# Expert slots per pass reduced from 128 to 72 in the mixture-of-experts dispatch, with the overflow passes taking the rest

A Trainium2 kernel in raw Bass, reviewed for correctness before it was run.

## The reference

~~~python
import math
import jax, jax.numpy as jnp
from jax import lax
import numpy as np
D_MODEL = 1024
BATCH = 1
SEQ = 256
DEPTH = 2
N_META = 16
N_EVEN = (DEPTH + 1) // 2
N_ODD = DEPTH // 2
EPS = 1e-5
D_SSD = D_MODEL // 2
SSD_HEADDIM = 64
SSD_HEADS = D_SSD // SSD_HEADDIM
SSD_GROUPS = 2
SSD_STATE = 128
SSD_CONV = 5
SSD_CHUNK = 128
SSD_CONV_DIM = D_SSD + 2 * SSD_GROUPS * SSD_STATE
D_DIFF = D_MODEL // 2
DIFF_HEADDIM = 64
DIFF_HEADS = D_DIFF // (2 * DIFF_HEADDIM)
ROPE_THETA = 500000.0
ROPE_DIM = DIFF_HEADDIM // 4
Q_BLOCK = 128
IN_AB = D_SSD + SSD_CONV_DIM + 2 * SSD_HEADS + 3 * D_DIFF
D_HYENA = D_MODEL
HYENA_SHORT = 3
HYENA_BANDS = 16
HYENA_EMB = 2 * HYENA_BANDS + 1
HYENA_FILTER_WIDTH = 64
HYENA_SHIFT = 0.05
HYENA_TARGET = 1e-2
HYENA_FAST_DECAY = 0.3
HYENA_SLOW_DECAY = 1.5
D_FF = 2816
N_EXPERTS = 8
TOP_K = 2
D_FF_EXPERT = 3584
kernel_name = 'hybrid_ssd_diffattn_hyena_moe_encoder'
F32 = jnp.float32
def rmsnorm(x, w):
    xf = x.astype(F32)
    y = xf * lax.rsqrt(jnp.mean(xf * xf, axis=-1, keepdims=True) + EPS)
    return y.astype(x.dtype) * w.astype(x.dtype)
def conv_centred(x, w, b):
    K, C = w.shape
    y = lax.conv_general_dilated(x, w[:, None, :].astype(x.dtype), window_strides=(1,),
                                 padding=[(K // 2, K // 2)],
                                 dimension_numbers=('NWC', 'WIO', 'NWC'),
                                 feature_group_count=C)
    return y + b.astype(x.dtype)
def swiglu(x, wg, wu, wd):
    return (jax.nn.silu(x @ wg) * (x @ wu)) @ wd
def rotary_tables(T):
    pos = jnp.arange(T, dtype=F32)
    inv_freq = ROPE_THETA ** (-jnp.arange(0, ROPE_DIM, 2, dtype=F32) / ROPE_DIM)
    ang = pos[:, None] * inv_freq[None, :]
    return jnp.cos(ang), jnp.sin(ang)
def partial_rotary(x, cos, sin):
    half = ROPE_DIM // 2
    c = cos[:, None, None, :].astype(x.dtype)
    s = sin[:, None, None, :].astype(x.dtype)
    x1 = x[..., :half]
    x2 = x[..., half:ROPE_DIM]
    return jnp.concatenate([x1 * c - x2 * s, x2 * c + x1 * s, x[..., ROPE_DIM:]], axis=-1)
def ssd_chunked(xs, dt, A, bm, cm):
    b, L, _, _ = xs.shape
    c = L // SSD_CHUNK
    r = SSD_HEADS // SSD_GROUPS
    xdt = (xs.astype(F32) * dt[..., None]).reshape(b, c, SSD_CHUNK, SSD_GROUPS, r, SSD_HEADDIM)
    a = (dt * A).reshape(b, c, SSD_CHUNK, SSD_GROUPS, r)
    bc = bm.astype(F32).reshape(b, c, SSD_CHUNK, SSD_GROUPS, SSD_STATE)
    cc = cm.astype(F32).reshape(b, c, SSD_CHUNK, SSD_GROUPS, SSD_STATE)
    a_cs = jnp.cumsum(a, axis=2)
    a_t = jnp.moveaxis(a_cs, 2, -1)
    seg = a_t[..., :, None] - a_t[..., None, :]
    lower = jnp.tril(jnp.ones((SSD_CHUNK, SSD_CHUNK), dtype=bool))
    lmat = jnp.exp(jnp.where(lower, seg, -jnp.inf))
    cb = jnp.einsum('bcign,bcjgn->bcgij', cc, bc)
    y_diag = jnp.einsum('bcgrij,bcjgrp->bcigrp', cb[:, :, :, None] * lmat, xdt)
    decay_states = jnp.exp(a_cs[:, :, -1:] - a_cs)
    states = jnp.einsum('bcjgn,bcjgrp->bcgrpn', bc, xdt * decay_states[..., None])
    chunk_decay = jnp.exp(a_cs[:, :, -1])
    def step(h, inp):
        st, dec = inp
        return h * dec[..., None, None] + st, h
    _, prev = lax.scan(step, jnp.zeros_like(states[:, 0]),
                       (jnp.moveaxis(states, 1, 0), jnp.moveaxis(chunk_decay, 1, 0)))
    y_off = jnp.einsum('bcign,cbgrpn->bcigrp', cc, prev) * jnp.exp(a_cs)[..., None]
    return (y_diag + y_off).reshape(b, L, SSD_HEADS, SSD_HEADDIM).astype(xs.dtype)
def ssd_direction(xs, dt, A, bm, cm, reverse):
    T = xs.shape[1]
    pad = SSD_CHUNK - N_META
    if reverse:
        xs, dt, bm, cm = [jnp.flip(t, axis=1) for t in (xs, dt, bm, cm)]
        widths = (0, pad)
    else:
        widths = (pad, 0)
    padf = lambda t: jnp.pad(t, [(0, 0), widths] + [(0, 0)] * (t.ndim - 2))
    y = ssd_chunked(padf(xs), padf(dt), A, padf(bm), padf(cm))
    y = y[:, widths[0]:widths[0] + T]
    return jnp.flip(y, axis=1) if reverse else y
def ssd_mixer(z, xbc, dt_raw, conv_w, conv_b, a_log, dt_bias, d_skip, norm_w):
    b, T, _ = xbc.shape
    xbc = jax.nn.silu(conv_centred(xbc, conv_w, conv_b))
    gn = SSD_GROUPS * SSD_STATE
    xs = xbc[..., :D_SSD].reshape(b, T, SSD_HEADS, SSD_HEADDIM)
    bm = xbc[..., D_SSD:D_SSD + gn].reshape(b, T, SSD_GROUPS, SSD_STATE)
    cm = xbc[..., D_SSD + gn:].reshape(b, T, SSD_GROUPS, SSD_STATE)
    y = (d_skip[0] + d_skip[1]).astype(xs.dtype)[:, None] * xs
    for direction in range(2):
        sl = slice(direction * SSD_HEADS, (direction + 1) * SSD_HEADS)
        dt = jax.nn.softplus(dt_raw[..., sl].astype(F32) + dt_bias[direction].astype(F32))
        A = -jnp.exp(a_log[direction].astype(F32))
        y = y + ssd_direction(xs, dt, A, bm, cm, reverse=(direction == 1))
    y = y.reshape(b, T, D_SSD) * jax.nn.silu(z)
    yg = y.reshape(b, T, SSD_GROUPS, D_SSD // SSD_GROUPS)
    return rmsnorm(yg, norm_w.reshape(SSD_GROUPS, -1)).reshape(b, T, D_SSD)
def diff_attn_block(qb, k, v, lam):
    s = jnp.einsum('bqhmd,bkhmd->bhmqk', qb, k).astype(F32) * (DIFF_HEADDIM ** -0.5)
    p = jax.nn.softmax(s, axis=-1)
    a = p[:, :, 0] - lam * p[:, :, 1]
    return jnp.einsum('bhqk,bkhe->bqhe', a.astype(v.dtype), v)
def diff_attention(qkv, cos, sin, lam_params, subln_w, lambda_init):
    b, T, _ = qkv.shape
    H, d = DIFF_HEADS, DIFF_HEADDIM
    q = partial_rotary(qkv[..., :D_DIFF].reshape(b, T, H, 2, d), cos, sin)
    k = partial_rotary(qkv[..., D_DIFF:2 * D_DIFF].reshape(b, T, H, 2, d), cos, sin)
    v = qkv[..., 2 * D_DIFF:].reshape(b, T, H, 2 * d)
    lp = lam_params.astype(F32)
    lam = jnp.exp(jnp.sum(lp[0] * lp[1])) - jnp.exp(jnp.sum(lp[2] * lp[3])) + lambda_init
    block = lambda qb: diff_attn_block(qb, k, v, lam)
    o_meta = block(q[:, :N_META])
    n_blk = (T - N_META) // Q_BLOCK
    qr = jnp.moveaxis(q[:, N_META:].reshape(b, n_blk, Q_BLOCK, H, 2, d), 1, 0)
    o_real = lax.map(block, qr)
    o_real = jnp.moveaxis(o_real, 0, 1).reshape(b, T - N_META, H, 2 * d)
    o = jnp.concatenate([o_meta, o_real], axis=1)
    o = rmsnorm(o, subln_w) * (1.0 - lambda_init)
    return o.reshape(b, T, D_DIFF)
def hyena_filters(T, w1, b1, w2, b2, w3, b3, w4, freq):
    pos = jnp.arange(T, dtype=F32)
    t = pos / (T - 1)
    bands = jnp.linspace(1e-4, HYENA_BANDS - 1, HYENA_BANDS, dtype=F32)
    ang = (2.0 * math.pi * pos / T)[:, None] * bands[None, :]
    zpos = jnp.concatenate([t[:, None], jnp.cos(ang), -jnp.sin(ang)], axis=-1)
    fr = freq.astype(F32)
    h = jnp.sin(fr[0] * (zpos @ w1.astype(F32) + b1.astype(F32)))
    h = jnp.sin(fr[1] * (h @ w2.astype(F32) + b2.astype(F32)))
    h = jnp.sin(fr[2] * (h @ w3.astype(F32) + b3.astype(F32)))
    h = h @ w4.astype(F32)
    max_decay = math.log(HYENA_TARGET) / HYENA_FAST_DECAY
    min_decay = math.log(HYENA_TARGET) / HYENA_SLOW_DECAY
    deltas = jnp.abs(jnp.linspace(min_decay, max_decay, D_HYENA, dtype=F32))
    decay = jnp.exp(-t[:, None] * deltas[None, :]) + HYENA_SHIFT
    h = h * jnp.concatenate([decay, decay], axis=-1)
    hf, hb = h[:, :D_HYENA], h[:, D_HYENA:]
    k = jnp.concatenate([hf, jnp.zeros((1, D_HYENA), F32), hb[:0:-1]], axis=0)
    return k / jnp.sum(jnp.abs(k), axis=0, keepdims=True)
def hyena_mixer(u, w_in, b_in, conv_w, conv_b, f_w1, f_b1, f_w2, f_b2, f_w3, f_b3, f_w4,
                f_freq, skip, w_out, b_out):
    b, T, _ = u.shape
    p = conv_centred(u @ w_in + b_in, conv_w, conv_b)
    x0 = p[..., :D_HYENA]
    x1 = p[..., D_HYENA:2 * D_HYENA]
    v = p[..., 2 * D_HYENA:] * x1
    k = hyena_filters(T, f_w1, f_b1, f_w2, f_b2, f_w3, f_b3, f_w4, f_freq)
    fv = jnp.fft.rfft(v.astype(F32), n=2 * T, axis=1)
    fk = jnp.fft.rfft(k, n=2 * T, axis=0)
    y = jnp.fft.irfft(fv * fk[None], n=2 * T, axis=1)[:, :T]
    y = (y + v.astype(F32) * skip.astype(F32)).astype(u.dtype) * x0
    return y @ w_out + b_out
def moe_swiglu(x, router, wg, wu, wd):
    b, T, D = x.shape
    xt = x.reshape(b * T, D)
    logits = (xt @ router).astype(F32)
    top_v, top_i = lax.top_k(logits, TOP_K)
    wts = jax.nn.softmax(top_v, axis=-1)
    gates = jnp.sum(jax.nn.one_hot(top_i, N_EXPERTS, dtype=F32) * wts[..., None], axis=1)
    out = jnp.zeros_like(xt)
    for e in range(N_EXPERTS):
        ye = swiglu(xt, wg[e], wu[e], wd[e])
        out = out + ye * gates[:, e:e + 1].astype(xt.dtype)
    return out.reshape(b, T, D)
def setup_inputs(seed: int = 0) -> dict:
    key = jax.random.key(seed)
    keys = jax.random.split(key, 64)
    counter = [0]
    def nk():
        k = keys[counter[0]]
        counter[0] += 1
        return k
    def nrm(shape, scale):
        return jax.random.normal(nk(), shape, F32) * scale
    def gain(shape):
        return 1.0 + 0.01 * jax.random.normal(nk(), shape, F32)
    E, O, D = N_EVEN, N_ODD, D_MODEL
    a_log = jnp.log(jax.random.uniform(nk(), (E, 2, SSD_HEADS), F32, 1.0, 16.0))
    dt0 = jnp.exp(jax.random.uniform(nk(), (E, 2, SSD_HEADS), F32, math.log(1e-3), math.log(1e-1)))
    dt_bias = dt0 + jnp.log(-jnp.expm1(-dt0))
    return {
        'x': nrm((BATCH, SEQ, D), 1.0),
        'meta_tokens': nrm((N_META, D), 1.0),
        'norm_mix_even': gain((E, D)),
        'w_in_ab': nrm((E, D, IN_AB), D ** -0.5),
        'ssd_conv_w': nrm((E, SSD_CONV, SSD_CONV_DIM), SSD_CONV ** -0.5),
        'ssd_conv_b': nrm((E, SSD_CONV_DIM), 0.01),
        'ssd_a_log': a_log,
        'ssd_dt_bias': dt_bias,
        'ssd_d': gain((E, 2, SSD_HEADS)),
        'ssd_norm_w': gain((E, D_SSD)),
        'diff_lambda': nrm((E, 4, DIFF_HEADDIM), 0.1),
        'diff_subln_w': gain((E, 2 * DIFF_HEADDIM)),
        'w_out_ab': nrm((E, D_SSD + D_DIFF, D), (D_SSD + D_DIFF) ** -0.5),
        'norm_ffn_even': gain((E, D)),
        'ffn_w_gate': nrm((E, D, D_FF), D ** -0.5),
        'ffn_w_up': nrm((E, D, D_FF), D ** -0.5),
        'ffn_w_down': nrm((E, D_FF, D), D_FF ** -0.5),
        'norm_mix_odd': gain((O, D)),
        'hy_w_in': nrm((O, D, 3 * D_HYENA), D ** -0.5),
        'hy_b_in': nrm((O, 3 * D_HYENA), 0.01),
        'hy_conv_w': nrm((O, HYENA_SHORT, 3 * D_HYENA), HYENA_SHORT ** -0.5),
        'hy_conv_b': nrm((O, 3 * D_HYENA), 0.01),
        'hy_f_w1': nrm((O, HYENA_EMB, HYENA_FILTER_WIDTH), HYENA_EMB ** -0.5),
        'hy_f_b1': nrm((O, HYENA_FILTER_WIDTH), 0.02),
        'hy_f_w2': nrm((O, HYENA_FILTER_WIDTH, HYENA_FILTER_WIDTH), HYENA_FILTER_WIDTH ** -0.5),
        'hy_f_b2': nrm((O, HYENA_FILTER_WIDTH), 0.02),
        'hy_f_w3': nrm((O, HYENA_FILTER_WIDTH, HYENA_FILTER_WIDTH), HYENA_FILTER_WIDTH ** -0.5),
        'hy_f_b3': nrm((O, HYENA_FILTER_WIDTH), 0.02),
        'hy_f_w4': nrm((O, HYENA_FILTER_WIDTH, 2 * D_HYENA), HYENA_FILTER_WIDTH ** -0.5),
        'hy_f_freq': gain((O, 3, HYENA_FILTER_WIDTH)),
        'hy_skip': nrm((O, D_HYENA), 0.1),
        'hy_w_out': nrm((O, D_HYENA, D), D_HYENA ** -0.5),
        'hy_b_out': nrm((O, D), 0.01),
        'norm_ffn_odd': gain((O, D)),
        'moe_router': nrm((O, D, N_EXPERTS), D ** -0.5),
        'moe_w_gate': nrm((O, N_EXPERTS, D, D_FF_EXPERT), D ** -0.5),
        'moe_w_up': nrm((O, N_EXPERTS, D, D_FF_EXPERT), D ** -0.5),
        'moe_w_down': nrm((O, N_EXPERTS, D_FF_EXPERT, D), D_FF_EXPERT ** -0.5),
        'final_norm': gain((D,)),
    }
def reference(x, meta_tokens, norm_mix_even, w_in_ab, ssd_conv_w, ssd_conv_b, ssd_a_log,
              ssd_dt_bias, ssd_d, ssd_norm_w, diff_lambda, diff_subln_w, w_out_ab,
              norm_ffn_even, ffn_w_gate, ffn_w_up, ffn_w_down, norm_mix_odd, hy_w_in, hy_b_in,
              hy_conv_w, hy_conv_b, hy_f_w1, hy_f_b1, hy_f_w2, hy_f_b2, hy_f_w3, hy_f_b3,
              hy_f_w4, hy_f_freq, hy_skip, hy_w_out, hy_b_out, norm_ffn_odd, moe_router,
              moe_w_gate, moe_w_up, moe_w_down, final_norm):
    b = x.shape[0]
    meta = jnp.broadcast_to(meta_tokens[None].astype(x.dtype), (b, N_META, D_MODEL))
    h = jnp.concatenate([meta, x], axis=1)
    T = h.shape[1]
    cos, sin = rotary_tables(T)
    o0 = D_SSD
    o1 = o0 + SSD_CONV_DIM
    o2 = o1 + 2 * SSD_HEADS
    for layer in range(DEPTH):
        i = layer // 2
        if layer % 2 == 0:
            proj = rmsnorm(h, norm_mix_even[i]) @ w_in_ab[i]
            ssd_out = ssd_mixer(proj[..., :o0], proj[..., o0:o1], proj[..., o1:o2],
                                ssd_conv_w[i], ssd_conv_b[i], ssd_a_log[i], ssd_dt_bias[i],
                                ssd_d[i], ssd_norm_w[i])
            lambda_init = 0.8 - 0.6 * math.exp(-0.3 * layer)
            attn_out = diff_attention(proj[..., o2:], cos, sin, diff_lambda[i],
                                      diff_subln_w[i], lambda_init)
            h = h + jnp.concatenate([ssd_out, attn_out], axis=-1) @ w_out_ab[i]
            h = h + swiglu(rmsnorm(h, norm_ffn_even[i]), ffn_w_gate[i], ffn_w_up[i], ffn_w_down[i])
        else:
            h = h + hyena_mixer(rmsnorm(h, norm_mix_odd[i]), hy_w_in[i], hy_b_in[i],
                                hy_conv_w[i], hy_conv_b[i], hy_f_w1[i], hy_f_b1[i],
                                hy_f_w2[i], hy_f_b2[i], hy_f_w3[i], hy_f_b3[i], hy_f_w4[i],
                                hy_f_freq[i], hy_skip[i], hy_w_out[i], hy_b_out[i])
            h = h + moe_swiglu(rmsnorm(h, norm_ffn_odd[i]), moe_router[i], moe_w_gate[i],
                               moe_w_up[i], moe_w_down[i])
    return rmsnorm(h, final_norm)[:, N_META:]
_drawn_inputs = setup_inputs
def setup_inputs(seed=0):
    import zlib
    import numpy as np
    out = dict(_drawn_inputs(seed))
    spreads = {}
    factors = {'ssd_d': 31.608,
     'diff_subln_w': 14.452,
     'norm_ffn_even': 3.599,
     'norm_mix_odd': 23.207,
     'hy_b_in': 24.781,
     'hy_conv_b': 21.253,
     'hy_f_b1': 8.0,
     'hy_f_b2': 4.483,
     'hy_f_b3': 8.0,
     'hy_f_freq': 8.0,
     'norm_ffn_odd': 110.233,
     'final_norm': 191.666,
     'ssd_conv_b': 6.211,
     'ssd_norm_w': 7.217,
     'hy_b_out': 64.0}
    for name, (base, spread) in spreads.items():
        noise = np.random.default_rng([zlib.crc32(name.encode()), seed]).standard_normal(out[name].shape)
        drawn = base * np.exp(spread * noise) if base else spread * noise
        out[name] = __import__('jax').numpy.asarray(drawn.astype(out[name].dtype))
    for name, factor in factors.items():
        out[name] = (out[name] * factor).astype(out[name].dtype)
    return out
~~~

## The kernel before

This version passed the check below.

Parts that the change does not touch are left out, as marked.

~~~python
from contextlib import ExitStack
import math
import numpy as np
import concourse.bass as bass
from concourse import mybir
F32 = mybir.dt.float32
F32R = mybir.dt.float32r
BF16 = mybir.dt.bfloat16
I32 = mybir.dt.int32
ALU = mybir.AluOpType
ACT = mybir.ActivationFunctionType
AX = mybir.AxisListType
P = 128
D = 1024
KT = D // P
SEQ = 256
META = 16
T = SEQ + META
TOKS = [(0, P), (P, P), (2 * P, T - 2 * P)]
EPS = 1e-5
HEADS = 8
CONV = 5
HALF = 256
ZT = T + META
ATT = 4
FF = 2816
FFT = FF // P
FEXP = 3584
NE = 8
HY = 3 * D
SHORT = 3
RING = 4
SLOT = 11 * 256
CAP = 128
WIDE = 512
STAGES = FEXP // WIDE
LATER = 2 * SEQ // (CAP + 1)
ITEMS = NE + LATER
PAIRS = NE // 2
LAMBDA_INIT = 0.8 - 0.6 * math.exp(-0.3 * 0)
TWO_PI_A = 6.28125
TWO_PI_B = 2.0 * math.pi - TWO_PI_A
ROUND = 12582912.0
C_NME, C_CW, C_CB, C_SNW, C_SUB, C_NFE, C_NMO, C_BIN, C_SKIP, C_BOUT, C_A = 0, 8, 48, 56, 60, 61, 69, 77, 101, 109, 117
C_HCW, C_HCB, C_NFO, C_FIN, C_B = 128, 200, 224, 232, 240
C_FV = 256
K_SIZES = [("ident", P), ("perm", P), ("cos", T), ("sin", T), ("uf", 3 * T), ("ub", 3 * T), ("cf", 3 * HALF), ("sf", 3 * HALF),
           ("ck", 2 * HALF), ("sk", 2 * HALF), ("ci", 2 * SEQ), ("si", 2 * SEQ), ("wc", KT * 2 * META), ("us", 2 * SEQ), ("iota", CAP), ("tri", NE * NE),
           ("nth", LATER * NE), ("expert", LATER * NE)]
K_AT = {}
_at = 0
for _name, _n in K_SIZES:
    K_AT[_name] = (_at, _n)
    _at += _n
K_ALL = _at
K_FIRST = K_AT["uf"][0]
def shape_constants():
    f32 = np.float32
    c = np.zeros((P, K_ALL), f32)
    def put(name, a):
        at, n = K_AT[name]
        c[:a.shape[0], at:at + n] = a.reshape(a.shape[0], n)
    def tiles(a):
        out = np.zeros((3, P) + a.shape[1:], f32)
        out.reshape((3 * P,) + a.shape[1:])[:a.shape[0]] = a
        return out.transpose(1, 0, 2)
    put("ident", np.eye(P, dtype=f32))
    perm = np.zeros((P, P), f32)
    cos = np.ones((P, T), f32)
    sin = np.zeros((P, T), f32)
    pos = np.arange(T, dtype=f32)
    inv = (f32(500000.0) ** (-np.arange(0, 16, 2, dtype=f32) / f32(16))).astype(f32)
    ang = pos[:, None] * inv[None, :]
    for base in (0, 64):
        for i in range(8):
            perm[base + 8 + i, base + i] = -1.0
            perm[base + i, base + 8 + i] = 1.0
            cos[base + i] = cos[base + 8 + i] = np.cos(ang[:, i])
            sin[base + i] = sin[base + 8 + i] = np.sin(ang[:, i])
    put("perm", perm)
    put("cos", cos)
    put("sin", sin)
    j, i = np.arange(T)[:, None], np.arange(T)[None, :]
    put("uf", tiles((j <= i).astype(f32)))
    put("ub", tiles((j >= i).astype(f32)))
    odd = 2.0 * np.pi * (np.arange(HALF) + 0.5) / (2 * HALF)
    w = odd[None, :] * (np.arange(T)[:, None] - META)
    put("cf", tiles(np.cos(w).astype(f32)))
    put("sf", tiles(np.sin(w).astype(f32)))
    two = lambda a: a.astype(f32).reshape(2, P, HALF).transpose(1, 0, 2)
    w = odd[None, :] * np.arange(HALF)[:, None]
    put("ck", two(np.cos(w)))
    put("sk", two(np.sin(w)))
    put("ci", two(np.cos(w).T / HALF))
    put("si", two(np.sin(w).T / HALF))
    us = (np.arange(SEQ)[:, None] < np.arange(SEQ)[None, :]).astype(f32)
    put("us", us.reshape(2, P, SEQ).transpose(1, 0, 2))
    put("iota", np.tile(np.arange(1, CAP + 1, dtype=f32), (P, 1)))
    put("tri", np.tile((np.arange(NE)[:, None] > np.arange(NE)[None, :]).astype(f32).reshape(1, -1), (P, 1)))
    put("nth", np.tile(np.repeat(np.arange(LATER), NE).astype(f32), (P, 1)))
    put("expert", np.tile(np.tile(np.arange(NE), LATER).astype(f32), (P, 1)))
    sel8 = np.repeat(np.eye(HEADS, dtype=f32), P, axis=1)
    t = pos / f32(T - 1)
    bands = np.linspace(1e-4, 15, 16, dtype=f32)
    ang = (f32(2.0 * math.pi) * pos / f32(T))[:, None] * bands[None, :]
    zpos = np.concatenate([t[:, None], np.cos(ang), -np.sin(ang)], axis=-1).T.astype(f32)
    zpos = np.ascontiguousarray(np.concatenate([zpos, zpos[:, HALF:HALF - META:-1]], axis=1))
    lo, hi = math.log(1e-2) / 1.5, math.log(1e-2) / 0.3
    deltas = np.abs(np.linspace(lo, hi, D, dtype=f32))
    window = (np.exp(-t[:, None] * deltas[None, :]) + f32(0.05)).astype(f32)
    late = np.concatenate([window[HALF:T], window[HALF:HALF - META:-1]], axis=0)
    late[META] = 0.0
    put("wc", late.T.reshape(KT, P, 2 * META).transpose(1, 0, 2))
    return {"k_table": c, "k_sel8": sel8, "k_zpos": zpos, "k_window": np.ascontiguousarray(tiles(window))}
class Steps:
    def __init__(self, eng, chain):
        self.eng, self.chain, self.count, self.i, self.per = eng, chain, {}, None, {}
    def __call__(self, ins, sem=None):
        sem = self.chain if sem is None else sem
        ins.then_inc(sem, 1)
        n = self.count[id(sem)] = self.count.get(id(sem), 0) + 1
        self.eng.wait_ge(sem, n if self.i is None or id(sem) not in self.per else self.per[id(sem)] * self.i + n)
    def credit(self, sem, n):
        self.count[id(sem)] = self.count.get(id(sem), 0) + n
    def loop(self, i, per):
        self.i, self.per = i, {id(s): k for s, k in per}
        self.start = dict(self.count)
    def end(self, times):
        for s, k in self.per.items():
            assert self.count.get(s, 0) - self.start.get(s, 0) == k, (self.count.get(s, 0), self.start.get(s, 0), k)
            self.count[s] = self.start.get(s, 0) + k * times
        self.i = None
def tile_order():
    order = []
    def add(group, first, n=1):
        order.extend((group, k) for k in range(first, first + n))
    add("xin", 0, 5)
    add("param", 0)
    add("ss1", 0)
    add("proj", 0, 4)
    add("dt", 0)
    add("proj", 4, 8)
    add("cs", 0, 3)
    add("xs", 0, 3)
    add("cb", 0, 6)
    for s in range(10):
        if s < 8:
            add("row", 2 * s, 2)
        if s < 6:
            add("proj", 12 + 2 * s, 2)
        if s >= 3 and s % 2 == 1:
            add("y", (s - 3) // 2)
    add("rope", 0, 8)
    add("gss", 0, 2)
    add("vt", 0, 3)
    add("score", 0, 6)
    for h in range(ATT):
        if h + 1 < ATT:
            add("score", 6 * h + 6, 6)
        add("at", 3 * h, 3)
        add("o", h)
    add("oss", 0, 4)
    add("mlp", 0)
    add("wo", 0, 4)
    add("mlp", 1)
    add("wo", 4, 4)
    add("ss2", 0)
    for b in range(FFT // 2):
        add("gate", 2 * b, 2)
        add("up", 2 * b, 2)
    add("mlp", 2)
    add("down", 0, 8)
    add("ss3", 0)
    add("kt", 0, 12)
    add("late", 0)
    add("kspec", 0, 8)
    add("kn", 0)
    add("hy", 0, 24)
    add("vx", 0, 6)
    add("vspec", 0, 8)
    add("inv", 0, 8)
    add("ho", 0, 6)
    add("xk", 0, 2)
    add("ho", 6, 2)
    add("xm", 0, 2)
    add("logit", 0)
    add("ss4", 0)
    add("pos", 0)
    return order
ORDER = tile_order()
NUMBER = {key: n for n, key in enumerate(ORDER)}
CREDIT = {"hy": 8, "gate": 4, "up": 4}
def trunk(nc, A, out):
    ctx = ExitStack()
    with ctx:
        sems = {}
        def sem(name):
            if name not in sems:
                sems[name] = ctx.enter_context(nc.semaphore(name))
            return sems[name]
        def sb(name, shape, dt=F32):
            return ctx.enter_context(nc.sbuf_tensor(name, shape, dt))
        ps = [ctx.enter_context(nc.psum_tensor(f"ps{i}", [P, 512], F32)) for i in range(8)]
        hT = sb("hT", [P, KT, T])
        with ExitStack() as early:
            xg_lo = early.enter_context(nc.sbuf_tensor("xg_lo", [P, KT, 2, CAP], F32R))
        xn = sb("xn", [P, KT, T])
        sq = sb("sq", [P, KT, T])
        rstd = sb("rstd", [P, T])
        ktab = sb("ktab", [P, K_ALL])
        sel8 = sb("sel8", [HEADS, HEADS * P])
        zpos = sb("zpos", [33, ZT])
        prow = sb("prow", [P, 3, P])
        par = sb("par", [P, 264])
        ones = sb("ones", [P, P])
        eps = sb("eps", [P, 1])
        bcast = sb("bcast", [P, 16 + 16 + 256 + 16 + 4])
        lam = sb("lam", [P, 8])
        wdt = sb("wdt", [P, KT, 16])
        fw1 = sb("fw1", [33, 64])
        fw23 = sb("fw23", [64, 2, 64])
        router = sb("router", [P, KT, NE])
        crd = sb("crd", [P, 16])
        zero16 = sb("zero16", [P, 512], BF16)
        tabf = sb("tabf", [1, 16])
        tab = sb("tab", [1, 16], I32)
        arena_n = 24800
        with ExitStack() as early:
            arena = early.enter_context(nc.sbuf_tensor("arena", [P, arena_n], F32))
            ring = early.enter_context(nc.sbuf_tensor("ring", [P, RING, SLOT], F32))
        def overlay(name, at, *dims):
            with ExitStack() as early:
                if at:
                    early.enter_context(nc.sbuf_tensor(name + "_at", [P, at], F32))
                return early.enter_context(nc.sbuf_tensor(name, [P] + list(dims), F32R))
# ... lines 236 to 239 left out
        with ExitStack() as early:
            raw = early.enter_context(nc.sbuf_tensor("raw", [P, 6, 2048], F32))
        w_lo = sb("w_lo", [P, 6, 2048], F32R)
        w_hi = sb("w_hi", [P, 6, 2048], F32R)
        xg_hi = sb("xg_hi", [P, KT, 2, CAP], F32R)
        eh_hi = sb("eh_hi", [P, 4, CAP], F32R)
        eh_lo = sb("eh_lo", [P, 4, CAP], F32R)
        xtk_hi = sb("xtk_hi", [P, 2, D], F32R)
        xtk_lo = sb("xtk_lo", [P, 2, D], F32R)
# ... lines 249 to 252 left out
        SEL = sb("SEL", [P, 2, 2, CAP], F32R)
        SELT = sb("SELT", [P, SEQ], F32R)
# ... lines 255 to 265 left out
        UF, UB, CF, SF = (const(n, 3) for n in ("uf", "ub", "cf", "sf"))
        CK, SK, CI, SI, US, WC = const("ck", 2), const("sk", 2), const("ci", 2), const("si", 2), const("us", 2), const("wc", KT)
        iota, tri, nth, expert = const("iota"), const("tri", NE), const("nth", LATER), const("expert", LATER)
        dt_bias, a_log, lam_in = bcast[:, 0:16], bcast[:, 16:32], bcast[:, 32:288]
        d_in, dskip = bcast[:, 288:304], bcast[:, 304:308]
# ... lines 271 to 284 left out
        CB = area(10272, 6, T)
        M = area(11904, 4, 3, T)
        RB = area(15168, 2, 3, T)
        W = area(16800, 2, 3, T)
# ... lines 289 to 304 left out
        KR = area(0, 2, D)
        KI = area(2048, 2, D)
        kfb = area(6144, 3, 2 * D)
        KE = area(12288, 2, D)
        KO = area(14336, 2, D)
# ... lines 310 to 319 left out
        YR = area(17936, 2, D)
        YI = area(19984, 2, D)
# ... lines 322 to 353 left out
        B_WO, B_FF, B_DN, B_HY, B_HO = 12, 16, 38, 46, 58
# ... lines 355 to 488 left out
        def _(act):
# ... lines 490 to 757 left out
            def item(i, g, first=False):
                S = STAGES * i
# ... lines 760 to 813 left out
        def _(dve):
            v = Steps(dve, sem("dve_chain"))
            V = nc.vector
# ... lines 817 to 1031 left out
                    v(V.tensor_tensor(kfb[0:n, lt, 512 * c:512 * c + 512], t[0:n, :], win[0:n, lt, 512 * (c % 2):512 * (c % 2) + 512], ALU.mult), used("kt"))
                if lt == 0:
                    v(V.memset(kfb[0:1, 0, D:2 * D], 0.0))
                V.memset(crd[:, 6:7], 0.0).then_inc(sem("kt_scaled"), 1)
                if lt < 2:
                    v(V.tensor_tensor(KE[:, lt, :], kfb[:, lt, 0:D], kfb[:, lt, D:2 * D], ALU.add), sem("ke_ready"))
            t = ready(dve, "late", 0)
            lateT = t[:, 0:2 * KT * META].rearrange("p (k a) -> p k a", k=KT)
            v(V.tensor_tensor(lateT, lateT, WC, ALU.mult))
            v(V.tensor_copy(coef, lateT[:, :, META:2 * META]))
            v(V.tensor_tensor(coef, coef, lateT[:, :, 0:META], ALU.add), used("late"))
            dve.wait_ge(used("ss3"), 1)
            v(V.reciprocal(rstd[:], rstd[:]))
            split_norm(C_NMO, "xn3_ready")
            dve.wait_ge(sem("ko_ready"), 2)
            for i, (pp, ts) in enumerate(((P, slice(0, 2)), (META, slice(2, 3)))):
                dve.wait_ge(sem("kabs_ready"), i + 1)
                v(V.tensor_tensor(kfb[0:pp, ts, 0:D], kfb[0:pp, ts, 0:D], kfb[0:pp, ts, D:2 * D], ALU.add), sem("kabs_sum"))
            t = ready(dve, "kn", 0)
            v(V.reciprocal(invn, t[:, 0:8]), used("kn"))
            v(V.tensor_tensor(coefn, coef, invn.rearrange("p (k a) -> p k a", a=1).to_broadcast([P, KT, META]), ALU.mult), sem("coef_ready"))
            dve.wait_ge(used("kspec"), 8)
            v(V.memset(pad[:, :, 0:1], 0.0))
            v(V.memset(pad[:, :, T + 1:T + 2], 0.0), sem("pad_zero"))
            V.memset(crd[:, 4:5], 0.0).then_inc(used("hy"), CREDIT["hy"])
            v.credit(sem("taps_ready"), 8)
            def taps(i, b):
                j = 8 * i + b
                dve.wait_ge(sem("tap0_ready"), 8 * i + b + 1)
                if isinstance(i, int):
                    o, w1, w2 = hyc[:, j, :], par[:, C_HCW + 24 + j:C_HCW + 25 + j], par[:, C_HCW + 48 + j:C_HCW + 49 + j]
                else:
                    o = hyc[:, bass.ds(j, 1), :].rearrange("p a t -> p (a t)")
                    w1, w2 = par[:, bass.ds(j + C_HCW + 24, 1)], par[:, bass.ds(j + C_HCW + 48, 1)]
                mult_add(o, pad[:, b, 1:1 + T], w1, o)
                mult_add(o, pad[:, b, 2:2 + T], w2, o, sem("taps_ready"))
            ring_low(B_HY)
            ring_low(B_HY + 1)
            with dve.Fori(0, 2) as i:
                v.loop(i, [(sem("taps_ready"), 8), (sem("dve_chain"), 8)])
                for b in range(8):
                    taps(i, b)
                    if b % 2:
                        ring_low(B_HY + b // 2 + 2, i)
                v.end(2)
            v(V.tensor_tensor(hyc[:, 8:16, :], hyc[:, 8:16, :], hyc[:, 0:8, :], ALU.mult), sem("v_ready"))
            for b in range(8):
                taps(2, b)
                if b in (1, 3):
                    ring_low(B_HY + b // 2 + 2, 2)
            for k in range(4):
                half, ft = k // 2, k % 2
                c = slice(512 * half, 512 * half + 512)
                if k >= 1:
                    dve.wait_ge(sem("spec_ready"), 2 * k)
                tr = ready(dve, "vspec", 2 * k)
                v(V.tensor_tensor(prod[:, 0, :], KR[:, ft, c], tr[:, :], ALU.mult), sem("prod_ready"))
                v(V.tensor_tensor(prod[:, 3, :], KI[:, ft, c], tr[:, :], ALU.mult), sem("prod_ready"))
                ti = ready(dve, "vspec", 2 * k + 1)
                v(V.tensor_tensor(prod[:, 1, :], KI[:, ft, c], ti[:, :], ALU.mult), sem("prod_ready"))
                v(V.tensor_tensor(prod[:, 2, :], KR[:, ft, c], ti[:, :], ALU.mult), sem("prod_ready"))
            for j in range(8):
                v(V.tensor_scalar(ytmp[:, 0, :], hyc[:, 8 + j, META:T], par[:, C_SKIP + j:C_SKIP + j + 1], None, ALU.mult))
                if j == 0:
                    dve.wait_ge(sem("late_ready"), 1)
                v(V.tensor_tensor(ytmp[:, 0, SEQ - META:SEQ], ytmp[:, 0, SEQ - META:SEQ], late[:, j, :], ALU.add))
                t = ready(dve, "inv", j)
                mult_add(ytmp[:, 1, :], t[:, 0:SEQ], invn[:, j:j + 1], ytmp[:, 0, :], used("inv"))
                v(V.tensor_tensor(xn[:, j, 0:SEQ], ytmp[:, 1, :], hyc[:, 16 + j, META:T], ALU.mult), sem("yh_ready"))
            v(V.memset(crd[:, 5:6], 0.0), sem("hyena_done"))
            def low_gu(j, S):
                dve.wait_ge(sem("gu_high"), 4 * S + (j + 1))
                V.tensor_tensor(w_lo[:, j, :], raw[:, j, :], w_hi[:, j, :].bitcast(F32), ALU.subtract).then_inc(sem("gu_split"), 1)
            def low_d(j, S):
                dve.wait_ge(sem("d_high"), 2 * S + (j + 1))
                V.tensor_tensor(w_lo[:, 4 + j, :], raw[:, 4 + j, :], w_hi[:, 4 + j, :].bitcast(F32), ALU.subtract).then_inc(sem("d_split"), 1)
            for j in range(8):
                t = ready(dve, "ho", j)
                mult_add(hT[:, j, META:T], t[:, 0:SEQ], par[:, C_BOUT + j:C_BOUT + j + 1], hT[:, j, META:T], used("ho"), ALU.add, ALU.add)
                v(V.tensor_scalar(xw[j], hT[:, j, META:T], par[:, C_NFO + j:C_NFO + j + 1], None, ALU.mult), sem("xw_ready"))
                if 2 <= j < 6:
                    low_gu(j - 2, 0)
            def turned_rows_low(half):
                group = ("xk", "xm")[half]
                for tt in range(2):
                    c = slice(512 * half, 512 * half + 512)
                    dve.wait_ge(sem("xtk_high"), 2 * half + tt + 1)
                    t = ready(dve, group, tt)
                    v(V.scalar_tensor_tensor(out=xtk_lo[:, tt, c], in0=t[:, :], scalar=rs[:, tt:tt + 1], in1=xtk_hi[:, tt, c].bitcast(F32),
                                             op0=ALU.mult, op1=ALU.subtract), used(group))
            lg, sh, ex = rt[:, 0:16], rt[:, 16:32], rt[:, 32:48]
            rank, pick = rt[:, 48:64], rt[:, 64:80]
            m1 = rt[:, 112:128]
            NI = ITEMS + 2
            place, gatev = rt[:, 384:384 + 2 * NI], rt[:, 412:412 + 2 * NI]
            place3, gate3 = place.rearrange("p (t i) -> p t i", t=2), gatev.rearrange("p (t i) -> p t i", t=2)
            gt_, eq_ = (rt[:, a:a + 128].rearrange("p (t e f) -> p t e f", t=2, e=NE) for a in (128, 256))
            by_tok = lambda a: a.rearrange("p (t e) -> p t e", t=2)
            over_e = lambda a: a.rearrange("p (t a) -> p t a", a=1).to_broadcast([P, 2, NE])
            v(V.memset(place, 0.0))
            dve.wait_ge(sem("row_root"), 1)
            v(V.reciprocal(rs, rs), sem("row_rstd"))
            t = ready(dve, "logit", 0)
            v(V.tensor_tensor(by_tok(lg), by_tok(t[:, 0:16]), over_e(rs), ALU.mult), used("logit"))
            l_f = lg.rearrange("p (t a f) -> p t a f", t=2, a=1).to_broadcast([P, 2, NE, NE])
            l_e = lg.rearrange("p (t e a) -> p t e a", t=2, a=1).to_broadcast([P, 2, NE, NE])
            tri2 = tri.rearrange("p (a e) f -> p a e f", a=1).to_broadcast([P, 2, NE, NE])
            v(V.tensor_tensor(gt_, l_f, l_e, ALU.is_gt))
            v(V.tensor_tensor(eq_, l_f, l_e, ALU.is_equal))
            v(V.tensor_tensor(eq_, eq_, tri2, ALU.mult))
            v(V.tensor_tensor(gt_, gt_, eq_, ALU.add))
            v(V.tensor_reduce(by_tok(rank), gt_, AX.X, ALU.add))
            v(V.tensor_scalar(pick, rank, 1.5, None, ALU.is_lt), sem("pick_ready"))
            v(V.tensor_reduce(m1[:, 0:2], by_tok(lg), AX.X, ALU.max))
            v(V.tensor_tensor(by_tok(sh), by_tok(lg), over_e(m1[:, 0:2]), ALU.subtract), sem("logit_shift"))
            turned_rows_low(0)
            t = ready(dve, "pos", 0)
            mult_add(place3[:, :, 0:NE], by_tok(t[:, 0:16]), 1.0, by_tok(pick), None, ALU.add, ALU.mult)
            def column(table, tt, i):
                return table[:, NI * tt + i:NI * tt + i + 1] if isinstance(i, int) else table[:, bass.ds(i + NI * tt, 1)]
            def select(i):
                for n in range(2):
                    for tt in range(2):
                        V.tensor_scalar(SEL[:, tt, n, :], iota, column(place, tt, i + n), None, ALU.is_equal).then_inc(sem("sel_ready"), 1)
            def select_gates(i):
                for n in range(2):
                    for tt in range(2):
                        V.tensor_copy(gcur[:, n, tt:tt + 1], column(gatev, tt, i + n)).then_inc(sem("gcur_ready"), 1)
            select(0)
            flag = rt[:, 448:456]
            v(V.tensor_scalar(flag, t[:, 16:24], float(CAP) + 0.5, None, ALU.is_gt), used("pos"))
            turned_rows_low(1)
            dve.wait_ge(sem("gate_exp"), 1)
            v(V.tensor_tensor(ex, ex, pick, ALU.mult))
            v(V.tensor_reduce(m1[:, 2:4], by_tok(ex), AX.X, ALU.add))
            v(V.reciprocal(m1[:, 4:6], m1[:, 2:4]))
            v(V.tensor_tensor(gate3[:, :, 0:NE], by_tok(ex), over_e(m1[:, 4:6]), ALU.mult))
            select_gates(0)
            nth_at, hit, prod3, place2 = (rt[:, a:a + n] for a, n in ((456, 8), (464, 24), (488, 24), (512, 16)))
            hit3, prod3 = hit.rearrange("p (k e) -> p k e", k=LATER), prod3.rearrange("p (k e) -> p k e", k=LATER)
            def over_k(a):
                return a.rearrange("p (k e) -> p k e", k=1).to_broadcast([P, LATER, NE])
            def hidden(S):
                dve.wait_ge(sem("sg_ready"), S + 1)
                dve.wait_ge(sem("gu_used"), 4 * S + 4)
                V.tensor_tensor(eh[:], esg[:], ps[1][:, :], ALU.mult).then_inc(sem("h_ready"), 1)
            def turned_low(S):
                dve.wait_ge(sem("eh_high"), S + 1)
                V.tensor_tensor(eh_lo[:].rearrange("p a b -> p (a b)"), ps[2][:, :],
                                eh_hi[:].rearrange("p a b -> p (a b)").bitcast(F32), ALU.subtract).then_inc(sem("eh_split"), 1)
            def gathered_low(g, part):
                for bank in range(2):
                    dve.wait_ge(sem("xg_high"), 4 * g + 2 * part + bank + 1)
                    k = 4 * part + 2 * bank
                    V.tensor_tensor(xg_lo[:, k:k + 2].rearrange("p k i a -> p (k i a)"), ps[6 + bank][:, :],
                                    xg_hi[:, k:k + 2].rearrange("p k i a -> p (k i a)").bitcast(F32), ALU.subtract).then_inc(sem("xg_split"), 1)
            def result_low(n):
                for half in range(2):
                    c = slice(512 * half, 512 * half + 512)
                    dve.wait_ge(sem("ye_high"), 2 * n + (half - 1))
                    V.scalar_tensor_tensor(out=ye_lo[:, c], in0=ps[4 + half][:, :], scalar=gslot[:, 0:1], in1=ye_hi[:, c].bitcast(F32),
                                           op0=ALU.mult, op1=ALU.subtract).then_inc(sem("ye_split"), 1)
            def add_result(i, c):
                dve.wait_ge(sem("comb_ready"), 4 * i - 4 + c + 1)
                V.tensor_tensor(hT[:, 2 * c:2 * c + 2, META:T], hT[:, 2 * c:2 * c + 2, META:T],
                                ps[6 + c % 2][:, :].rearrange("p (a b) -> p a b", a=2), ALU.add).then_inc(sem("comb_used"), 1)
            def later_table():
                v(V.tensor_reduce(tabf[0:1, 0:1], flag[0:1, :], AX.X, ALU.add))
                v(V.tensor_tensor_scan(nth_at, flag, flag, 0.0, ALU.add, ALU.bypass))
                v(V.tensor_tensor(nth_at, nth_at, flag, ALU.subtract))
                v(V.tensor_tensor(hit3, over_k(nth_at), nth, ALU.is_equal))
                v(V.tensor_tensor(hit3, hit3, over_k(flag), ALU.mult))
                v(V.tensor_tensor(prod3, hit3, expert, ALU.mult))
                v(V.memset(tabf[0:1, 1:2], float(NE - 1)))
                v(V.tensor_reduce(tabf[0:1, 2:2 + LATER], prod3[0:1], AX.X, ALU.add))
                v(V.tensor_copy(tab[0:1, 0:2 + LATER], tabf[0:1, 0:2 + LATER]), sem("later_table"))
                v(V.tensor_scalar(place2.rearrange("p (t e) -> p t e", t=2), place3[:, :, 0:NE], -float(CAP), None, ALU.add))
                for tt in range(2):
                    v(V.tensor_tensor(prod3, hit3, over_k(place2[:, NE * tt:NE * tt + NE]), ALU.mult))
                    v(V.tensor_reduce(place3[:, tt, NE:ITEMS], prod3, AX.X, ALU.add))
                    v(V.tensor_tensor(prod3, hit3, over_k(gatev[:, NI * tt:NI * tt + NE]), ALU.mult))
                    v(V.tensor_reduce(gate3[:, tt, NE:ITEMS], prod3, AX.X, ALU.add))
            def item(i, g, following=None, first=False):
                S = STAGES * i
                if not first:
                    low_gu(0, S)
                    hidden(S - 1)
                    low_gu(1, S)
                if g is not None:
                    gathered_low(g, 0)
                if not first:
                    low_gu(2, S)
                if g is not None:
                    gathered_low(g, 1)
                if first:
                    later_table()
                else:
                    low_gu(3, S)
                for s in range(STAGES):
                    if s == 1 and not first:
                        result_low(i)
                    if s or not first:
                        low_d(0, S + (s - 1))
                        turned_low(S + (s - 1))
                        low_d(1, S + (s - 1))
                    if s == 1 and not first:
                        add_result(i, 0)
                        add_result(i, 1)
                    if s == 5 and following is not None:
                        dve.wait_ge(sem("sel_turned"), i + 1)
                        select(following)
                        select_gates(following)
                    if s < STAGES - 1:
                        low_gu(0, S + (s + 1))
                        hidden(S + s)
                        low_gu(1, S + (s + 1))
                        if s == 1 and not first:
                            add_result(i, 2)
                            add_result(i, 3)
                        low_gu(2, S + (s + 1))
                        low_gu(3, S + (s + 1))
            item(0, 0, first=True)
            item(1, None, 2)
            with dve.Fori(1, PAIRS) as p:
                item(2 * p, p)
                item(2 * p + 1, None, 2 * p + 2)
            more = dve.value_load(tab[0:1, 0:1], min_val=0, max_val=LATER)
            with dve.If(more > 0):
                with dve.Fori(0, more) as j:
                    item(j + NE, j + PAIRS, j + (NE + 1))
            end = STAGES * more + (STAGES * NE - 1)
            hidden(end)
            low_d(0, end)
            turned_low(end)
            low_d(1, end)
            result_low(more + NE)
            for c in range(4):
                add_result(more + NE, c)
                dve.wait_ge(sem("comb_used"), 4 * more + (4 * NE - 3 + c))
                for k in (2 * c, 2 * c + 1):
                    V.tensor_scalar(xn[:, k, 0:SEQ], hT[:, k, META:T], par[:, C_FIN + k:C_FIN + k + 1], None, ALU.mult).then_inc(sem("final_xn"), 1)
            dve.wait_ge(sem("final_root"), 2)
            V.reciprocal(rstd[:, 0:2], rstd[:, 0:2]).then_inc(sem("final_rstd"), 1)
            dve.wait_ge(sem("final_rstd"), 1)
            for tt in range(2):
                dve.wait_ge(sem("final_turn"), tt + 1)
                V.tensor_scalar(osb2[:, tt, 0:512], ps[2 + tt][:, :], rstd[:, tt:tt + 1], None, ALU.mult).then_inc(sem("out_ready_dve"), 1)
        @block.tensor
        def _(pe):
            def open_tile(group, k):
                n = NUMBER[(group, k)]
                if n >= 8:
                    g, j = ORDER[n - 8]
                    if g == "vspec":
                        pe.wait_ge(sem("prod_ready"), 2 * j + 2)
                    else:
                        pe.wait_ge(used(g), j + 1 + CREDIT.get(g, 0))
                return ps[n % 8]
            def close(ins):
                ins.then_inc(sem("tile_ready"), 1)
            def mm(o, l, r, start=True, stop=True):
                return nc.tensor.matmul(o, l, r, start=start, stop=stop)
            def product(o, hi, lo, moving, start, stop):
                mm(o, hi, moving[0], start, False)
                mm(o, hi, moving[1], False, False)
                return mm(o, lo, moving[0], False, stop)
            def split_block(n, k=KT):
                return [a.rearrange("p (k n) -> p k n", k=k) for a in ((ring_hi if n < B_HY else ring_hi2)[:, n % 2, 0:256 * k], ring_lo[:, n % RING, 0:256 * k])]
            def turn(o, src, n=P):
                return nc.tensor.transpose(o, src, ident[0:n, 0:n])
            def arrived(n):
                pe.wait_ge(slot_in[n % RING], 16 * (n // RING + 1))
            def linear(group, j0, n, rhs, cols=T, coming=None):
                arrived(n)
                w = slot(n)
                for j in range(2):
                    o = open_tile(group, j0 + j)
                    for k in range(KT):
                        if coming is not None and j == 0:
                            pe.wait_ge(coming, k + 1)
                        last = mm(o[:, 0:cols], w[:, k, 128 * j:128 * j + 128], rhs[:, k, 0:cols], k == 0, k == KT - 1)
                    close(last)
            def sum_squares(group, k, lo, hi, cols=slice(0, T)):
                o = open_tile(group, k)
                for q in range(lo, hi):
                    last = mm(o[:, 0:cols.stop - cols.start], ones[:], sq[:, q, cols], q == lo, q == hi - 1)
                close(last)
            def add_squares(group, s, k0, n, toks=slice(0, T)):
                o = open_tile(group, 0) if k0 == 0 else ps[NUMBER[(group, 0)] % 8]
                for k in range(k0, k0 + n):
                    pe.wait_ge(sem(s), k + 1)
                    last = mm(o[:, 0:toks.stop - toks.start], ones[:], sq[:, k, toks], k == 0, k == KT - 1)
                if k0 + n == KT:
                    close(last)
            pe.wait_ge(sem("ident_in"), 16)
            pe.wait_ge(sem("x_in"), 32)
            for tt in range(2):
                for half in range(2):
                    o = open_tile("xin", 2 * tt + half)
                    for c in range(4):
                        k = 4 * half + c
                        last = turn(o[:, P * c:P * c + P], xtok[:, tt, P * k:P * k + P])
                    close(last)
            o = open_tile("xin", 4)
            for k in range(KT):
                last = turn(o[:, META * k:META * k + META], mtok[0:META, P * k:P * k + P], META)
            close(last)
# ... lines 1339 to 1612 left out
            pe.wait_ge(sem("pick_ready"), 1)
            o = open_tile("pos", 0)
            pick = rt[:, 64:80]
            mm(o[:, 0:NE], US[:, 0, 0:P], pick[:, 0:NE])
# ... lines 1617 to 1654 left out
            def gather(g, part):
# ... lines 1656 to 1661 left out
                for d in range(4 * part, 4 * part + 4):
                    o = ps[6 + d // 2 % 2][:, 2 * CAP * (d % 2):2 * CAP * (d % 2) + 2 * CAP]
                    for tt in range(2):
                        sel = SEL[:, tt].rearrange("p i a -> p (i a)")
# ... lines 1666 to 1676 left out
            def item(i, g, n, first=False):
                S = STAGES * i
# ... lines 1679 to 1706 left out
            pe.wait_ge(used("logit"), 1)
            pe.wait_ge(used("pos"), 1)
            pe.wait_ge(used("xk"), 2)
            item(0, 0, 0, True)
# ... lines 1711 to 1739 left out
_INS = ["x", "meta_tokens", "norm_mix_even", "w_in_ab", "ssd_conv_w", "ssd_conv_b", "ssd_a_log", "ssd_dt_bias", "ssd_d",
# ... lines 1741 to 1744 left out
def kernel(**inputs):
# ... lines 1746 to 1752 left out
    for name, a in list(given.items()) + list(shape_constants().items()):
        arrays[f"in_{name}_dram"] = a
        args[name] = nc.dram_tensor(f"in_{name}_dram", a.shape, _mybir.dt.from_np(a.dtype), kind="ExternalInput").ap()
    out = nc.dram_tensor("out_0_dram", (1, SEQ, D), _mybir.dt.float32, kind="ExternalOutput").ap()
# ... lines 1757 to 1760 left out
~~~

## The change

Each expert pass now fills at most 72 of its 128 slots. The slot numbers beyond 72 in the `iota` table become -1000, which no token's place can equal. Experts chosen by more than 72 tokens are flagged, and their remaining tokens, renumbered by subtracting 72, are computed in the extra passes that the run-time count `more` drives. Buffer shapes stay at `CAP` = 128, so the rest of the pipeline keeps its layout while the overflow passes do real work.

~~~diff
--- before.py
+++ after.py
@@ -94,9 +94,9 @@
     put("ci", two(np.cos(w).T / HALF))
     put("si", two(np.sin(w).T / HALF))
     us = (np.arange(SEQ)[:, None] < np.arange(SEQ)[None, :]).astype(f32)
     put("us", us.reshape(2, P, SEQ).transpose(1, 0, 2))
-    put("iota", np.tile(np.arange(1, CAP + 1, dtype=f32), (P, 1)))
+    put("iota", np.tile(np.where(np.arange(CAP) < 72, np.arange(1, CAP + 1), -1000).astype(f32), (P, 1)))
     put("tri", np.tile((np.arange(NE)[:, None] > np.arange(NE)[None, :]).astype(f32).reshape(1, -1), (P, 1)))
     put("nth", np.tile(np.repeat(np.arange(LATER), NE).astype(f32), (P, 1)))
     put("expert", np.tile(np.tile(np.arange(NE), LATER).astype(f32), (P, 1)))
     sel8 = np.repeat(np.eye(HEADS, dtype=f32), P, axis=1)
@@ -1158,9 +1158,9 @@
                     for tt in range(2):
                         V.tensor_copy(gcur[:, n, tt:tt + 1], column(gatev, tt, i + n)).then_inc(sem("gcur_ready"), 1)
             select(0)
             flag = rt[:, 448:456]
-            v(V.tensor_scalar(flag, t[:, 16:24], float(CAP) + 0.5, None, ALU.is_gt), used("pos"))
+            v(V.tensor_scalar(flag, t[:, 16:24], 72.5, None, ALU.is_gt), used("pos"))
             turned_rows_low(1)
             dve.wait_ge(sem("gate_exp"), 1)
             v(V.tensor_tensor(ex, ex, pick, ALU.mult))
             v(V.tensor_reduce(m1[:, 2:4], by_tok(ex), AX.X, ALU.add))
@@ -1204,9 +1204,9 @@
                 v(V.tensor_tensor(prod3, hit3, expert, ALU.mult))
                 v(V.memset(tabf[0:1, 1:2], float(NE - 1)))
                 v(V.tensor_reduce(tabf[0:1, 2:2 + LATER], prod3[0:1], AX.X, ALU.add))
                 v(V.tensor_copy(tab[0:1, 0:2 + LATER], tabf[0:1, 0:2 + LATER]), sem("later_table"))
-                v(V.tensor_scalar(place2.rearrange("p (t e) -> p t e", t=2), place3[:, :, 0:NE], -float(CAP), None, ALU.add))
+                v(V.tensor_scalar(place2.rearrange("p (t e) -> p t e", t=2), place3[:, :, 0:NE], -72.0, None, ALU.add))
                 for tt in range(2):
                     v(V.tensor_tensor(prod3, hit3, over_k(place2[:, NE * tt:NE * tt + NE]), ALU.mult))
                     v(V.tensor_reduce(place3[:, tt, NE:ITEMS], prod3, AX.X, ALU.add))
                     v(V.tensor_tensor(prod3, hit3, over_k(gatev[:, NI * tt:NI * tt + NE]), ALU.mult))
~~~

## The check

The check is the build for the chip, then a run in the instruction-level simulator with its race detector on. The run must end, and the outputs must be finite and agree with the reference within bounds. The ways it can end:

A. it passes
B. a data race: two accesses to the same memory (SBUF, PSUM or DRAM) that nothing orders, a PSUM bank conflict among them
C. a semaphore race: a wait that different increments can meet, or an increment or clear that is not ordered with a wait and can change what the wait sees
D. deadlock or hang: instructions wait on each other for ever, whether the build finds the cycle, the simulator stops, or the run times out
E. NaN or inf turns up in an output or on the way
F. wrong values: finite, but they differ from the reference by more than the check allows
G. a read of memory that was never written or still holds another tile's data, or an access out of bounds
H. the build refuses the kernel: no space, an operand or instruction that the hardware rules do not allow, or a check of the builder such as low-precision accumulation
I. the chip stops the program with an error

## The review, before the run

The edit changes three constants that must agree, and it probably makes a run-time loop execute that ordinary routing would leave at zero trips.

**Agreement of the constants.** A picked token's place is `(t + 1) * pick`, so 1 to 256, and an unpicked one has 0.
- `select` compares it with 1..72 and -1000, so places 73 and up match nothing in the first pass.
- `flag` is count > 72.5, so 73 is the first flagged count.
- `place2` is place - 72, so 73..144 become 1..72. Unpicked tokens become -72 and earlier ones -71..0, and none of these is in `iota`.
- Every token with place up to 144 is therefore computed exactly once.

**Empty slots.** Slots 72..127 of `SEL` are all zero. They gather zeros, give silu(0)·0 = 0 and carry no gate. Half-empty passes already occurred with 128 slots, so this is safe.

**Capacity of the overflow table.** This deserves the least trust. `LATER = 2 * SEQ // (CAP + 1)` is still 512 // 129 = 3, a bound proved for 128 slots.
- With 72 slots, up to 512 // 73 = 7 experts could be flagged, and an expert above 144 tokens would need a third pass.
- Four flagged experts would break `max_val=LATER`, read `tab` beyond its five written entries and drop tokens. A count above 144 would drop tokens silently.
- So the result rests on the routing. 256 tokens with two choices each over 8 experts average 64 per expert.
- The router's input is dominated by the Hyena product of three projections, roughly 10^3 against about 13 for the older residual. Its token-common part is well under a few percent.
- The spread is then about 7 to 10 tokens, so one to three experts above 72 is typical. Four is unlikely, and 144 is about eight deviations away.

**Columns.** `NI = ITEMS + 2` = 13.
- The last overflow trip, j = 2, calls `select(11)`, which reads columns 11 and 12, inside the table. `place` is wholly cleared by `V.memset(place, 0.0)`.
- `gatev` has no visible memset, and only columns 0..10 are written. With two or more overflow passes, `select_gates` copies column 11 into `gcur[:, 1]`.
- Overflow passes appear to use only half 0, so the value should be unused. It matters only if that storage was never written and the copy itself is refused.

**Semaphores over the extra trips.**
- `sel_ready` is 4 after `select(0)` and gains 4 in items 1, 3, 5 and 7, reaching 20 = 4·(4+1) for gather 4. It then gains 4 per overflow item while g = j + 4 rises by one, so it stays in step.
- `sel_turned` is awaited as i + 1, one per item.
- `gathered_low` waits 4g + 2·part + bank + 1, and g never skips.
- `hidden`, `low_gu` and `low_d` count by S = 7i, and `end = STAGES * more + (STAGES * NE - 1)` closes the tail for any `more`.
- The final `comb_used` wait is 4·more + 29 + c, which is all earlier results plus the current one.

**Reuse in flight.**
- `xg_lo` is rewritten after `hidden(S - 1)`, which waits `gu_used` at 4S, so the previous item's gate and up products have finished. This does not depend on whether gathers come every item or every second item.
- `SEL` is rewritten at s = 5 after this item's gather was consumed and `sel_turned` arrived.
- Banks 6 and 7 alternate between gather and combine. The PE side is hidden; a wait written in pairs there would hang on the second overflow item.

**Table timing.** `later_table` runs in item 0 on the `dve_chain`. Columns 8 and 9 are first read in item 7.

**Numerics.** Splitting an expert only changes the order in which results are added to `hT`.

A 74, B 4, C 2, D 5, E 3, F 7, G 3, H 1, I 1.

Forecast: A

## The result

The version read memory that it had not written, or went out of bounds.

~~~text
RuntimeError: Attempt to read data for sbuf tensor rt (id: 59) accessed memory that's potentially conflicting with
  - ring_lo (line 235, 
~~~

## The repair

A later version passed the same check. Against the failing version:

~~~diff
--- before.py
+++ after.py
@@ -1122,19 +1122,19 @@
             lg, sh, ex = rt[:, 0:16], rt[:, 16:32], rt[:, 32:48]
             rank, pick = rt[:, 48:64], rt[:, 64:80]
             m1 = rt[:, 112:128]
             NI = ITEMS + 2
             place, gatev = rt[:, 384:384 + 2 * NI], rt[:, 412:412 + 2 * NI]
             place3, gate3 = place.rearrange("p (t i) -> p t i", t=2), gatev.rearrange("p (t i) -> p t i", t=2)
             gt_, eq_ = (rt[:, a:a + 128].rearrange("p (t e f) -> p t e f", t=2, e=NE) for a in (128, 256))
             by_tok = lambda a: a.rearrange("p (t e) -> p t e", t=2)
             over_e = lambda a: a.rearrange("p (t a) -> p t a", a=1).to_broadcast([P, 2, NE])
-            v(V.memset(place, 0.0))
+            v(V.memset(rt[:, 384:412 + 2 * NI], 0.0))
             dve.wait_ge(sem("row_root"), 1)
             v(V.reciprocal(rs, rs), sem("row_rstd"))
             t = ready(dve, "logit", 0)
             v(V.tensor_tensor(by_tok(lg), by_tok(t[:, 0:16]), over_e(rs), ALU.mult), used("logit"))
             l_f = lg.rearrange("p (t a f) -> p t a f", t=2, a=1).to_broadcast([P, 2, NE, NE])
             l_e = lg.rearrange("p (t e a) -> p t e a", t=2, a=1).to_broadcast([P, 2, NE, NE])
             tri2 = tri.rearrange("p (a e) f -> p a e f", a=1).to_broadcast([P, 2, NE, NE])
             v(V.tensor_tensor(gt_, l_f, l_e, ALU.is_gt))
             v(V.tensor_tensor(eq_, l_f, l_e, ALU.is_equal))
~~~

## Why

**The unwritten columns.** `NI = ITEMS + 2` is 13, since `ITEMS` is 8 + 3 = 11. The gate table is `gatev = rt[:, 412:412 + 2 * NI]`, two rows of 13 columns, one row per token tile.

The printed code writes it in two places only. `v(V.tensor_tensor(gate3[:, :, 0:NE], ...))` fills columns 0 to 7. In `later_table`, `gate3[:, tt, NE:ITEMS]` fills columns 8 to 10. No printed line writes columns 11 and 12: `rt` columns 423 and 424 in the first row, 436 and 437 in the second. The sister table is safe, because `v(V.memset(place, 0.0))` covers all 26 of its columns.

**The read.** `select_gates(i)` copies `column(gatev, tt, i + n)` for n = 0 and 1, so it looks one item ahead.

- The first call `select_gates(0)`, the static items and the `Fori(1, PAIRS)` loop pass 0, 2, 4, 6 and 8, so they read at most column 9.
- The overflow loop runs `item(j + NE, j + PAIRS, j + (NE + 1))`, so stage s = 5 of trip j reads columns j + 9 and j + 10.
- Trip j = 0 reads columns 9 and 10, both written.
- Trip j = 1 reads columns 10 and 11. No printed line writes column 11.

The fault therefore needs `more` to be at least 2.

**What the change did.** Lowering the flag threshold from 128.5 to 72.5 lets more experts be flagged. Over 8 experts, 512 assignments average 64 each, so a count above 72 needs far less imbalance than one above 128. The hole in `gatev` was already there. The earlier version passed, which fits a run with at most one overflow pass.

**The message.** It names `rt` as the tensor read and `ring_lo` as the conflicting one. Line 235 is the `return` of `overlay`, which places a tensor at a chosen offset. The bytes at those `rt` columns still counted as `ring_lo`'s, because nothing had written them through `rt`.

**The repair.** Its single line replaces the memset of `place` by `v(V.memset(rt[:, 384:412 + 2 * NI], 0.0))`, which is columns 384 to 437: `place`, the two-column gap and all of `gatev`. It stands before every write of `gatev` on the same engine's chain, so it erases no real gate.

This is a cure. Items 11 and 12 do not exist, and zero is the right gate for them, just as `place` already holds zero for them. The three constants set to 72 are untouched by the repair and had no part in the refused read beyond making the second overflow trip run.

**Not settled.** The message is cut off and gives neither instruction nor column, so column 11 at j = 1 is counted from the code. The value of `more` is not printed. `LATER` stays 3 after the repair, although 72 slots allow up to 7 flagged experts. The passing run shows only that, with its routing, the outputs stayed within the bounds.

## On a chip

Only the checker is shown to object. By the code, a chip would copy leftover `ring_lo` words into `gcur[:, 1]` at j = 1, and into both halves at j = 2 if that trip runs. The matching `SEL` halves are all zero because `place` is zero there, and a further trip, if there is one, overwrites both tables, but the lines that consume `gcur` are left out, so harmlessness is likely and not proved.

## The review in hindsight

The review found the cause and chose another letter. It wrote that "`gatev` has no visible memset, and only columns 0..10 are written" and that with two or more overflow passes `select_gates` copies column 11.

It then set this aside: "Overflow passes appear to use only half 0, so the value should be unused. It matters only if that storage was never written and the copy itself is refused." Whether the value is used later does not decide the matter, because `V.tensor_copy(gcur[:, n, tt:tt + 1], column(gatev, tt, i + n))` is itself the read. The printed part of the Vector program runs unbroken from the definition of `gatev` to the overflow loop and holds no other write of it. The `overlay` function also showed that this kernel reuses storage under several names.

Its own estimate, "one to three experts above 72 is typical", made two overflow passes a likely event. Joined with the column count, that called for far more than 3 on G. It named the overflow table's capacity as the place of least trust instead, and the repaired version passed with that capacity unchanged.

## What to carry to other kernels

When a change makes a run-time loop take more trips, list every index that depends on the trip and compare the largest with what has been written, look-ahead reads included. Padding columns that exist so an index may run past the last item need initial values, and sister tables read by the same index should be cleared alike. A value that is later ignored is still read by the copy that fetches it, and the simulator refuses such a copy from SBUF while the bytes still belong to another tensor.
